# A change to a kernel

A Trainium2 kernel in raw Bass. Each change is traced through the code before it is run; then its result is given, and at the end why.

## The inputs

From the reference program:

~~~python
D_MODEL = 1024
BATCH = 1
SEQ = 256
DEPTH = 2
HEAD_DIM = 64
FOX_HEADS = 4
NSA_HEADS = 6
NSA_KV_HEADS = 2
DSA_HEADS = 6
MIX_WIDTH = (FOX_HEADS + NSA_HEADS + DSA_HEADS) * HEAD_DIM
ROPE_THETA = 10000.0
Q_BLOCK = 128
NSA_Q_BLOCK = 64
CMP_LEN = 32
CMP_STRIDE = 16
CMP_HIDDEN = 2 * HEAD_DIM
SEL_BLOCK = 64
SEL_TOPN = 16
WINDOW = 512
IDX_HEADS = 4
IDX_DIM = 64
DSA_TOPK = 256
N_EXPERTS = 64
N_GROUPS = 8
TOPK_GROUPS = 4
MOE_TOPK = 8
EXPERT_DIM = 256
SHARED_DIM = 256
ROUTED_SCALE = 2.5
MOE_BLOCK = 256
ALPHA = (2 * DEPTH) ** 0.25
BETA = (8 * DEPTH) ** -0.25
LN_EPS = 1e-5
NEG = -1e30
FORCE = 1e6
N_IN = sum(width for _, width in SEGMENTS)
kernel_name = 'hybrid_fox_nsa_dsa_moe_deepnorm'
_drawn_inputs = setup_inputs
def setup_inputs(seed: int = 0) -> dict:
    key = jax.random.key(seed)
    ks = jax.random.split(key, 24)
    def nrm(k, shape, scale):
        return jax.random.normal(k, shape, jnp.float32) * scale
    L = DEPTH
    return {
        'x': nrm(ks[0], (BATCH, SEQ, D_MODEL), 1.0),
        'w_in': nrm(ks[1], (L, D_MODEL, N_IN), D_MODEL ** -0.5),
        'fox_forget_bias': 3.0 + nrm(ks[2], (L, FOX_HEADS), 0.5),
        'cmp_pos_k': nrm(ks[3], (L, CMP_LEN, HEAD_DIM), 0.1),
        'cmp_w1_k': nrm(ks[4], (L, CMP_LEN * HEAD_DIM, CMP_HIDDEN), (CMP_LEN * HEAD_DIM) ** -0.5),
        'cmp_w2_k': nrm(ks[5], (L, CMP_HIDDEN, HEAD_DIM), CMP_HIDDEN ** -0.5),
        'cmp_pos_v': nrm(ks[6], (L, CMP_LEN, HEAD_DIM), 0.1),
        'cmp_w1_v': nrm(ks[7], (L, CMP_LEN * HEAD_DIM, CMP_HIDDEN), (CMP_LEN * HEAD_DIM) ** -0.5),
        'cmp_w2_v': nrm(ks[8], (L, CMP_HIDDEN, HEAD_DIM), CMP_HIDDEN ** -0.5),
        'w_out': nrm(ks[9], (L, MIX_WIDTH, D_MODEL), MIX_WIDTH ** -0.5 * BETA),
        'ln1_g': 1.0 + nrm(ks[10], (L, D_MODEL), 0.01),
        'ln1_b': nrm(ks[11], (L, D_MODEL), 0.01),
        'w_router': nrm(ks[12], (L, D_MODEL, N_EXPERTS), D_MODEL ** -0.5),
        'b_router': nrm(ks[13], (L, N_EXPERTS), 0.01),
        'w_gate': nrm(ks[14], (L, N_EXPERTS, D_MODEL, EXPERT_DIM), D_MODEL ** -0.5),
        'w_up': nrm(ks[15], (L, N_EXPERTS, D_MODEL, EXPERT_DIM), D_MODEL ** -0.5),
        'w_down': nrm(ks[16], (L, N_EXPERTS, EXPERT_DIM, D_MODEL), EXPERT_DIM ** -0.5 * BETA),
        'ws_gate': nrm(ks[17], (L, D_MODEL, SHARED_DIM), D_MODEL ** -0.5),
        'ws_up': nrm(ks[18], (L, D_MODEL, SHARED_DIM), D_MODEL ** -0.5),
        'ws_down': nrm(ks[19], (L, SHARED_DIM, D_MODEL), SHARED_DIM ** -0.5 * BETA),
        'ln2_g': 1.0 + nrm(ks[20], (L, D_MODEL), 0.01),
        'ln2_b': nrm(ks[21], (L, D_MODEL), 0.01),
    }
def setup_inputs(seed=0):
    import zlib
    import numpy as np
    out = dict(_drawn_inputs(seed))
    spreads = {}
    factors = {'cmp_pos_k': 4.265}
    for name, (base, spread) in spreads.items():
        noise = np.random.default_rng([zlib.crc32(name.encode()), seed]).standard_normal(out[name].shape)
        drawn = base * np.exp(spread * noise) if base else spread * noise
        out[name] = jnp.asarray(drawn.astype(out[name].dtype))
    for name, factor in factors.items():
        out[name] = (out[name] * factor).astype(out[name].dtype)
    return out
~~~

## The kernel

This version passes the check below. Parts that the changes do not touch are left out, as marked.

~~~python
import numpy as np
import concourse.bass as bass
from concourse import mybir
from contextlib import ExitStack
F32 = mybir.dt.float32
F32R = mybir.dt.float32r
BF16 = mybir.dt.bfloat16
I32 = mybir.dt.int32
ALU = mybir.AluOpType
ACT = mybir.ActivationFunctionType
AX = mybir.AxisListType.X
P = 128
DEPTH, D, T = 2, 1024, 256
TT = T // P
KD = D // P
HD = 64
# ... lines 17 to 19 left out
PIECE = 256
N_IN_PIECES, N_OUT_PIECES = 11, 4
CROWS = 32
FROWS = 32
RING = 5
STREAM = [("in", c) for c in range(7)] + [("cmp", 0), ("cmp", 1)] + [("in", c) for c in range(7, 11)] + [("out", n) for n in range(4)]
SPLIT_IN = [n for n, (what, c) in enumerate(STREAM) if what == "in" and c >= 2]
SPLIT_OUT = [n for n, (what, c) in enumerate(STREAM) if what == "out"]
SPLIT = SPLIT_IN + SPLIT_OUT
HI_RING = 4
LAST_IN_SLOT = STREAM.index(("in", 10)) % RING
assert LAST_IN_SLOT not in [n % RING for n in SPLIT_OUT]
LO_VECTOR = (2, 3, 6, 14, 15, 16)
LO_POOL = [n for n in SPLIT if n not in LO_VECTOR]
CMP_LEN, CMP_STRIDE = 32, 16
NC = (T - CMP_LEN) // CMP_STRIDE + 1
CPAIRS = CMP_LEN // 2
TOPK = min(256, T // 4)
NE, EF = 64, 256
# ... lines 39 to 41 left out
PAIRS = NE // 2
# ... lines 43 to 49 left out
EW = KD * 2 * EF + (EF // P) * D
EGU = KD * 2 * EF
QUARTERS, HALVES = 4, 2
CHUNKS = QUARTERS + HALVES
# ... lines 54 to 79 left out
class Order:
    def __init__(self, eng, sem):
        self.eng, self.sem, self.n = eng, sem, 0
    def mark(self, ins):
        self.n += 1
        ins.then_inc(self.sem, 1)
    def link(self, ins):
        self.mark(ins)
        self.eng.wait_ge(self.sem, self.n)
    def settle(self):
        if self.n:
            self.eng.wait_ge(self.sem, self.n)
    def restart(self):
        self.settle()
        self.eng.sem_clear(self.sem)
        self.n = 0
def build(nc, x, x_t, first, pieces, rows, small, moe_w, ws, router, lnw, consts, out):
    ctx = ExitStack()
    with ctx:
        at = [(nc.sbuf_base + 63) // 64 * 64]
        def place(name, shape, dt=F32, where=None):
            size = int(np.prod(shape[1:])) * (2 if dt == BF16 else 4)
            size = (size + 31) // 32 * 32
            start = at[0] if where is None else where[0]
            t = nc.alloc_sbuf_tensor_at(name, shape, dt, offset=start)
            if where is None:
                at[0] += size
            else:
                where[0] += size
            return t
        ex = [place(f"expert_weights{s}", [P, CHUNKS, 2, EW // CHUNKS]) for s in range(2)]
        sp_at = [at[0] - 8 * EW]
        hi_ring = place("piece_hi", [P, HI_RING, KD, PIECE], F32R, where=sp_at)
        x_hi = place("x_hi", [P, KD, T], F32R, where=sp_at)
        x_lo = place("x_lo", [P, KD, T], F32R, where=sp_at)
        assert sp_at[0] <= at[0]
        ring_at = at[0]
        piece = [place(f"piece{s}", [P, KD, PIECE]) for s in range(RING)]
        lo_ring = place("piece_lo", [P, RING, KD, PIECE], F32R, where=[ring_at])
        piece_lo = [lo_ring[:, s] for s in range(RING)]
        moe_at, ring_end = [ring_at], at[0]
# ... lines 121 to 126 left out
        assert at[0] - shared_at == EW * 4
        ln_at = at[0]
        prob = place("prob", [P, 2, 2, 3 * P])
        probT = [place("probT0", [P, 2, 3 * P]), place("probT1", [P, 2, 3 * P], where=[shared_at + 4 * 16 * T])]
        c_rows = place("c_rows", [P, 2, T], where=[ln_at + 4 * 2 * 3 * P])
# ... lines 132 to 134 left out
        rtmp = place("rtmp", [P, 2, 3 * P], where=[ln_at])
# ... lines 136 to 166 left out
        assert at[0] <= nc.sbuf_usable_end
        cmask_f = place("cmask_f", [P, P], where=score_at)
        wsh = place("shared_weights", [P, EW], where=[shared_at])
        lnp = place("ln_rows", [P, 2, D], where=[ln_at])
        ra = [route_at]
        wr = place("router_w", [P, KD, NE], where=ra)
        rt = place("route", [P, 5, TT, NE], where=[ln_at + 4 * 2 * D + 0])
        SLOT = 4 * KD * PIECE
        xs1 = [place(f"x_part{j}_1", [P, D], BF16, where=moe_at) for j in range(3)]
        xgT = place("gathered", [P, KD, P], F32, where=moe_at)
        hot = [place(f"hot{s}", [P, TT, 2, SLOTS], BF16, where=moe_at) for s in range(2)]
        h_sb = place("h_sb", [P, EF], F32, where=moe_at)
        hT = place("hT", [P, EF // P, P], F32, where=moe_at)
        sig = place("sig", [P, EF], F32, where=moe_at)
# ... lines 181 to 191 stand in the diff
        gw2 = place("gate_weights", [P, TT, NE, 3], BF16, where=ra)
        gwr = place("gate_rest", [P, NE], F32, where=ra)
        gwp = [place(f"pair_gates{s}", [P, TT, 6], BF16, where=ra) for s in range(2)]
        gslot = place("gate_slot", [P, 2], F32, where=ra)
        flag = place("overflow", [1, 1], I32, where=ra)
        rsm = place("route_small", [P, 40], F32, where=ra)
        slb = place("selected_bits", [P, TT, NE], BF16, where=ra)
        upperb = place("upper_bits", [P, P], BF16, where=ra)
        assert ra[0] <= route_at + 4 * 2 * CPAIRS * CROWS + 4 * PIECE, ra[0] - route_at
        sh_at = [ln_at + 4 * (2 * D + 5 * TT * NE)]
        rest0_at = list(sh_at)
        shT = place("shared_hT", [P, 2, T], F32, where=sh_at)
        shS = place("shared_sig", [P, 2, T], F32, where=sh_at)
        assert sh_at[0] <= route_at
        rest = [place("x_rest0", [P, D], F32, where=rest0_at), place("x_rest1", [P, D], F32, where=[ring_at + 4 * SLOT])]
# ... lines 207 to 213 left out
        def at(s, n, layers_back=0):
            return s, n + (here[0] - layers_back) * per_layer[s]
# ... lines 216 to 219 left out
        piece_ld = [sem(f"piece_loaded{s}", 16 * len(range(s or RING, len(STREAM), RING))) for s in range(RING)]
        gu_ld = [[sem(f"gate_up_quarter{q}_loaded{s}", 16 * PAIRS // 2 - 16 * (q == 0 and s == 0)) for s in range(2)] for q in range(QUARTERS)]
        ahead_ld = sem("quarter_ahead_loaded", 16)
        dn_ld = [[sem(f"down_half{c}_loaded{s}", 16 * PAIRS // 2) for s in range(2)] for c in range(HALVES)]
        small_ld, ln_ld, ws_ld, wr_ld = sem("smalls_loaded", 32), sem("ln_rows_loaded", 32), sem("shared_loaded", 16), sem("router_loaded", 16)
        xt_ps, xt_sb = sem("x_transposed", 8), sem("xT_ready", 8)
        proj = sem("projected", 2 * N_IN_PIECES)
# ... lines 227 to 239 left out
        mix = sem("mixed", 2 * TT)
# ... lines 241 to 258 left out
        main, overs = Sweep("main_", PAIRS), [Sweep(f"over{l}_", 0) for l in range(DEPTH)]
# ... lines 260 to 262 left out
        hi_ready, lo_dve, lo_pool = sem("piece_hi_ready", len(SPLIT)), sem("piece_lo_by_vector", len(LO_VECTOR)), sem("piece_lo_by_gpsimd", len(LO_POOL))
        heads_split = sem("heads_split", KD)
        def piece_count(n):
            return 16 * (n // RING + (n % RING > 0))
# ... lines 267 to 271 left out
        def hi_free(eng, n):
            q = SPLIT.index(n)
            if q >= HI_RING:
                what, c = STREAM[SPLIT[q - HI_RING]]
                assert what == "in"
                eng.wait_ge(*at(proj, 2 * c + 2))
        def flat_piece(t):
            return t[:, :, :].rearrange("p k c -> p (k c)")
        def hi_slot(n):
            return (SPLIT.index(n) - SPLIT.index(SPLIT_OUT[0])) % HI_RING
        def hi_of(n):
            return hi_ring[:, hi_slot(n)]
# ... lines 284 to 306 left out
        def normalised(eng, second, t, layers_back=0):
            eng.wait_ge(*at(ln_done, second * TT + t + 1, layers_back))
        def copy_xT(act, first, t, banks, layers_back=0):
            for g in range(2):
                act.wait_ge(*at(xt_ps, first + 2 * t + g + 1, layers_back))
                act.copy(xT[:, 4 * g:4 * g + 4, t * P:(t + 1) * P], banks[g].rearrange("p (k c) -> p k c", k=4)).then_inc(xt_sb, 1)
        def first_half(eng, layer, half):
            ks = slice(half * KD // 2, (half + 1) * KD // 2)
            return eng.dma_start(piece[0][:, ks, :], first[layer, half].rearrange("p (k c) -> p k c", k=KD // 2)).then_inc(first_piece[half], 16)
        with nc.Block() as block:
            @block.sync
            def _(sp):
                for layer in range(DEPTH):
                    here[0] = layer
                    over, over_ld = overs[layer], over_lds[layer]
                    def of(t):
                        return t[layer:layer + 1]
                    def load_first(to, n, half=None):
                        if n == 0:
                            return first_half(sp, to, half)
                        return sp.dma_start(piece[n][:, :, :], pieces[to, n].rearrange("p (k c) -> p k c", k=KD))
                    def load_piece(n):
                        if n >= RING:
                            what, m = STREAM[n - RING]
                            if what == "in":
                                sp.wait_ge(*at(proj, 2 * m + 2))
                            else:
                                sp.wait_ge(*at(hid, 1))
                        sp.dma_start(piece[n % RING][:, :, :],
                                     of(pieces)[0, n].rearrange("p (k c) -> p k c", k=KD)).then_inc(piece_ld[n % RING], 16)
                    def chunk(pair, j):
                        return of(moe_w)[0, bass.ds(pair, 1), j].rearrange("n p (e c) -> p (n e) c", e=2)
                    def load_chunk(s, j, pair):
                        ld = gu_ld[j] if j < QUARTERS else dn_ld[j - QUARTERS]
                        sp.dma_start(ex[s][:, j, :, :], chunk(pair, j)).then_inc(ld[s], 16)
                    def refill(s, pair, chunks=range(CHUNKS)):
                        for j in chunks:
                            if j < QUARTERS:
                                sp.wait_ge(*at(main.gu, QUARTERS * (pair - 2) + j + 1))
                            else:
                                sp.wait_ge(*at(main.dn, HALVES * (pair - 2) + j - QUARTERS + 1))
                            load_chunk(s, j, pair)
                    if layer == 0:
                        for g in range(2):
                            sp.dma_start(xT[:, 4 * g:4 * g + 4, :], x_t[g]).then_inc(x_ld[g], 16)
                        load_first(0, 1).then_inc(piece_ld[1], 16)
                        sp.dma_start(rope_cs[:, :, :, :], consts["rope"]).then_inc(rope_ld, 16)
                        load_first(0, 2).then_inc(piece_ld[2], 16)
                        sp.dma_start(ident[:, :], consts["ident"]).then_inc(once, 16)
                        load_first(0, 3).then_inc(piece_ld[3], 16)
                        for dst, src in ((cmask_f[:, :], consts["cmask"]), (misc_c[:, :], consts["misc"]), (upper[:, :, :], consts["upper"])):
                            sp.dma_start(dst, src).then_inc(once, 16)
                        load_first(0, 4).then_inc(piece_ld[4], 16)
                    sp.dma_start(smalls[:, :], of(small).rearrange("l p c -> p (l c)")).then_inc(small_ld, 16)
                    sp.dma_start(biases[:, :], of(rows)[0].partition_broadcast(P)).then_inc(small_ld, 16)
                    if layer == 0:
                        sp.dma_start(x_sb[:, :, :], x.rearrange("b (t p) d -> p (b t) d", p=P)).then_inc(rows_ld, 16)
                    for n in range(RING, N_IN_PIECES + 2 + N_OUT_PIECES):
# ... lines 365 to 383 stand in the diff
                    refill(1, 3)
                    refill(0, 4, range(1, CHUNKS))
                    refill(1, 5)
# ... lines 387 to 392 stand in the diff
                        sp.wait_ge(*at(combined, 2 * TT))
                        with sp.Fori(0, ROUNDS - 1) as r:
                            with sp.Fori(0, PAIRS) as n:
                                sp.wait_ge(*at(over.sc, r * PAIRS + n + 1))
                                sp.dma_start(ex[0][:, :, :, :].rearrange("p j e c -> p j (e c)"), of(moe_w)[0, bass.ds(n, 1)].rearrange("n j p c -> p (n j) c")).then_inc(over_ld, 16)
                        sp.wait_ge(*at(over.sc, (ROUNDS - 1) * PAIRS + 1))
                        if layer + 1 < DEPTH:
                            for g in range(2):
                                load_first(layer + 1, 0, g)
                            for n in range(1, RING):
                                load_first(layer + 1, n).then_inc(piece_ld[n], 16)
                    with sp.Else():
                        if layer + 1 < DEPTH:
                            sp.wait_ge(*at(main.gat, 2 * PAIRS))
                            for n in (2, 3):
                                load_first(layer + 1, n).then_inc(piece_ld[n], 16)
# ... lines 409 to 411 left out
                            for n in (1, 4):
                                load_first(layer + 1, n).then_inc(piece_ld[n], 16)
                        else:
                            sp.nop()
                for t in range(TT):
                    for c in range(1 + t):
                        cols = slice(c * 512, (c + 1) * 512) if t else slice(0, D)
                        sp.wait_ge(*at(ln_done, TT + 1 + t + c))
                        sp.dma_start(out[0, t * P:(t + 1) * P, cols], x_sb[:, t, cols]).then_inc(stored, 16)
                sp.wait_ge(stored, 16 * 3)
            @block.tensor
            def _(pe):
                for layer in range(DEPTH):
                    here[0] = layer
                    over, over_ld = overs[layer], over_lds[layer]
                    def three_products(out_, n, t, ks, opens=True):
                        cols = slice(t * P, (t + 1) * P)
                        hi, lo = hi_of(n), piece_lo[n % RING]
                        for k in ks:
                            pe.matmul(out_, x_hi[:, k, cols], hi[:, k, :], start=(k == 0 and opens), stop=False, skip_group_check=True)
                            pe.matmul(out_, x_hi[:, k, cols], lo[:, k, :], start=False, stop=False, skip_group_check=True)
                            mm = pe.matmul(out_, x_lo[:, k, cols], hi[:, k, :], start=False, stop=(k == KD - 1), skip_group_check=True)
                        return mm
                    def project_tile(c, t, ks=range(KD)):
                        n = STREAM.index(("in", c))
                        if t == 0 and ks[0] == 0:
# ... lines 438 to 440 left out
                            else:
                                pe.wait_ge(*at(piece_ld[n % RING], piece_count(n)))
# ... lines 443 to 447 left out
                        else:
                            for k in range(KD):
                                mm = pe.matmul(ps_proj(c, t), xT[:, k, t * P:(t + 1) * P], piece[n % RING][:, k, :],
                                               start=(k == 0), stop=(k == KD - 1))
                        if ks[-1] == KD - 1:
                            mm.then_inc(proj, 1)
# ... lines 454 to 468 left out
                    def pair_dots(b0, b1, tq, tk, more=True):
                        for q, (a, w) in enumerate(((0, P), (P, 2 * P))):
                            for h, b in ((0, b0), (1, b1)):
                                r = slice(h * HD, (h + 1) * HD)
# ... lines 473 to 489 left out
                    def cmp_hidden():
                        pe.wait_ge(*at(c_ready, 2))
                        for kv in range(2):
                            n = STREAM.index(("cmp", kv))
                            pe.wait_ge(*at(piece_ld[n % RING], piece_count(n)))
                        pe.wait_ge(*at(pad_ready, 1))
                        pe.wait_ge(*at(blk_ready, 2))
                        for i in range(CPAIRS):
                            for kv in range(2):
                                n = STREAM.index(("cmp", kv))
                                w1 = piece[n % RING][:, :, :].rearrange("p k c -> p (k c)")
# ... lines 501 to 578 left out
                    def add_values(v):
                        what, u = TURNS[v]
                        pe.wait_ge(*at(pt_sb, v + 1))
                        if what == "unit":
                            kind, o, i = UNITS[u]
                            first, last = kind != "win", kind not in ("slc", "win")
# ... lines 585 to 599 left out
                    def project_first(t, g):
                        for k in range(4 * g, 4 * g + 4):
                            mm = pe.matmul(ps_proj(0, t), xT[:, k, t * P:(t + 1) * P], piece[0][:, k, :], start=(k == 0), stop=(k == KD - 1))
                        if g == 1:
                            mm.then_inc(proj, 1)
# ... lines 605 to 685 left out
                    def out_product(t, c, ks):
                        cols = slice(t * P, (t + 1) * P)
                        first = SPLIT_OUT[2 * c]
# ... lines 689 to 719 left out
                    for k in range(early_k, KD):
                        pe.wait_ge(*at(heads_split, k + 1))
                        for c in range(2):
                            mm = out_product(0, c, (k,))
                            if k == KD - 1:
                                mm.then_inc(mix, 1)
                    for c in range(2):
                        out_product(1, c, range(KD)).then_inc(mix, 1)
# ... lines 728 to 834 left out
                    def step(s, n, i, first=False, last=False, opens=False, part=None, parts_read=0, from_ahead=False):
# ... lines 836 to 846 left out
                        if not last:
                            if not first:
                                pe.wait_ge(*at(main.yl, 2 * n))
                            gather(main, 1 - s, n + 2)
                            pe.wait_ge(*at(main.hotT, n + 1))
                            turn_slots(main, 1 - s)
                        if last:
                            add_back(main, 1 - s, n)
                        turn_h(main, n + 1)
                        if part is not None:
                            shared_part(part)
                        if not first and not last:
                            add_back(main, 1 - s, n, opens=opens)
                        if not last:
                            pe.wait_ge(*at(main.xg, 2 * (n + 2)))
                        down(main, ex[s], n + 1, loaded=[(dn_ld[c][s], 16 * i + 16) for c in range(HALVES)])
                    pe.wait_ge(*at(split_b, TT))
                    pe.wait_ge(*at(split_c, TT))
                    gather(main, 0, 1)
                    for n in range(3):
                        step(n % 2, n, n // 2, first=(n == 0), opens=(n == 1), from_ahead=(n == 2))
# ... lines 868 to 875 left out
                    step(1, PAIRS - 1, PAIRS // 2 - 1, last=True)
                    add_back(main, 1, PAIRS, last=True)
                    more = pe.value_load(flag[0:1, 0:1], min_val=0, max_val=1)
                    with pe.If(more > 0):
                        pe.nop().then_inc(over.sc, 1)
# ... lines 881 to 890 left out
                    with pe.Else():
                        pe.nop()
            @block.scalar
            def _(act):
                own = Order(act, act_own)
                for layer in range(DEPTH):
# ... lines 897 to 902 left out
                    def read_plain(c):
                        for t in range(TT):
                            act.wait_ge(*at(proj, 2 * c + t + 1))
                            ps, slot = ps_proj(c, t), (2 * c + t) % 4
                            if c == 2:
                                act.copy(vbuf[:, t, 0:V_S], ps[:, 0:V_S]).then_inc(out_act, 1)
                            elif c == 6:
                                act.copy(vbuf[:, t, V_F:V_F + PIECE], ps).then_inc(out_act, 1)
                            elif c == 3:
                                act.wait_ge(*at(turned, 2 + t + 1))
                                act.copy(hq[:, slot, 0:P], ps[:, 0:P]).then_inc(hq_act, 1)
                                act.copy(vbuf[:, t, V_S:V_S + P], ps[:, P:2 * P]).then_inc(out_act, 1)
                            else:
                                if c == 5:
                                    act.wait_ge(*at(turned, 4 + t + 1))
                                act.copy(hq[:, slot, :], ps).then_inc(hq_act, 1)
                    def read_turned(c):
                        for t in range(TT):
# ... lines 921 to 923 left out
                            cols = slice(t * P, (t + 1) * P)
                            halves = (slice(0, HD), slice(HD, P))
                            if c == 1:
                                for src, n in ((0, T_IK), (1, T_DK)):
                                    for dst in range(2):
                                        own.mark(act.copy(qkT[halves[dst], n, cols], b[halves[src], 0:P]))
                            elif c in TILE_OF:
                                n = TILE_OF[c]
                                src = b[:, 0:2 * P].rearrange("p (a c) -> p a c", a=2)
                                if c in (4, 7, 10):
                                    own.mark(act.activation(qkT[:, n:n + 2, cols], src, ACT.Copy, scale=SCALE))
                                elif c in (8, 9):
                                    own.mark(act.activation(qkT[:, n, cols], src[:, 0], ACT.Copy, scale=SCALE))
                                    own.mark(act.copy(qkT[:, n + 1, cols], src[:, 1]))
                                else:
                                    own.mark(act.copy(qkT[:, n:n + 2, cols], src))
                            if c in (1, 3):
                                kv, o = (0, P) if c == 1 else (1, 0)
                                lo = 1 if t == 0 else 0
                                for g in range(GRP):
                                    own.mark(act.copy(cmpT[0:HD, kv, g, cols], b[halves[g], o:o + P]))
                                    own.mark(act.copy(cmpT[HD:P, kv, g, t * P + lo - 1:(t + 1) * P - 1], b[halves[g], o + lo:o + P]))
                            own.settle()
                            act.nop().then_inc(turned_out, 1)
# ... lines 948 to 953 left out
                    def misc():
                        own.settle()
# ... lines 956 to 963 left out
                        act.wait_ge(*at(dots_free, 4))
                        if layer == 0:
                            act.wait_ge(once, 16 * 4)
                        for j in range(2):
                            act.activation(c_rows[:, j, :], bank[6][:, 0:T], ACT.Identity, scale=row_mix[:, 2 * j:2 * j + 1],
                                           bias=row_mix[:, 2 * j + 1:2 * j + 2]).then_inc(c_ready, 1)
                    def split_hi(n):
# ... lines 971 to 976 stand in the diff
                    else:
                        act.wait_ge(*at(main.dn, 2 * PAIRS, 1))
                        split_hi(2)
                        deviation(3, (0, 1), 1)
                        split_hi(3)
                        for t in range(TT):
                            copy_xT(act, 4, t, (bank[4 + 2 * t], bank[5 + 2 * t]), 1)
                    for g in range(2):
                        if layer == 0:
                            act.wait_ge(x_ld[g], 16)
                        else:
                            act.wait_ge(*at(xt_sb, 7 + g, 1))
                        act.copy(x_hi[:, 4 * g:4 * g + 4, :], xT[:, 4 * g:4 * g + 4, :]).then_inc(xhi_ready, 1)
                    if layer == 0:
                        split_hi(2)
# ... lines 992 to 1000 stand in the diff
                    relu_dots(0)
                    read_plain(4)
                    relu_dots(1)
                    read_turned(3)
                    split_hi(9)
                    read_plain(5)
                    fox_rows_out()
                    read_turned(4)
                    split_hi(10)
                    read_plain(6)
                    read_turned(5)
                    split_hi(11)
                    def exps(u):
# ... lines 1014 to 1016 left out
                        for h in range(2):
                            for q, (a, w) in enumerate(((0, P), (P, 2 * P))):
                                c = 2 * h + q
                                own.mark(act.activation(prob[:, u % 2, h, a:a + w], bank[score_bank(u) + h][:, a:a + w], ACT.Exp,
                                                        bias=sm_neg[:, u % 2, c:c + 1], accum_out=sm_sum[:, u % 2, c:c + 1]))
                        own.settle()
                        act.nop().then_inc(e_ready, 1)
                    def heads_out(v):
                        what, u = TURNS[v]
                        kind, o, _ = UNITS[u] if what == "unit" else ("cmp", 2 + u, 0)
                        if kind in ("fox", "dsa", "cmp"):
                            act.wait_ge(*at(pv, v + 1))
                            act.copy(xT[:, o, :], head_out(o)).then_inc(o_sb, 1)
                    def probs_out(v):
                        what, u = TURNS[v]
                        act.wait_ge(*at(pt_ps, v + 1))
                        if v >= 2:
                            act.wait_ge(*at(pv, v - 1))
                        if what == "unit":
                            own.mark(act.copy(probT[v % 2][:, :, :], banks[:, 4:6, 0:3 * P]))
                        else:
                            own.mark(act.copy(probT[v % 2][0:NC, :, :].rearrange("p h c -> p (h c)")[:, 0:2 * T], bank[4][0:NC, :]))
                        own.settle()
# ... lines 1040 to 1049 stand in the diff
                    act.wait_ge(*at(hg_ps, 1))
                    act.copy(hgT[:, :], bank[7][:, P:P + 2 * CROWS]).then_inc(hg_sb, 1)
                    probs_out(1)
                    act.wait_ge(*at(kv_ps, 1))
                    act.copy(kcT[:, 0:NC], bank[6][:, 0:NC]).then_inc(kv_sb, 1)
                    act.copy(vc_sb[0:NC, :, :], bank[6][0:NC, 64:64 + P].rearrange("p (g c) -> p g c", g=GRP)).then_inc(kv_sb, 1)
                    split_hi(SPLIT_OUT[1])
                    heads_out(1)
                    read_turned(8)
                    exps(2)
                    read_turned(9)
                    act.wait_ge(*at(sc_sub, 1))
                    act.activation(pc[:, :, :, 0:NC], pc[:, :, :, 0:NC], ACT.Exp).then_inc(sc_exp, 1)
                    split_hi(SPLIT_OUT[2])
                    exps(3)
                    probs_out(2)
# ... lines 1066 to 1073 stand in the diff
                        probs_out(v)
                        heads_out(v - 1)
# ... lines 1076 to 1081 stand in the diff
                        act.activation(rt[:, 0, t, :], bank[5][:, t * NE:(t + 1) * NE], ACT.Sigmoid).then_inc(lg_exp, 1)
                    def split_again(t):
                        act.wait_ge(*at(split_rest, t + 1))
                        act.copy(xs[1][t][:, :], rest[t][:, :]).then_inc(split_b, 1)
                    deviation(1, (0,))
                    split_x(0)
                    copy_xT(act, 0, 0, (bank[4], bank[5]))
                    split_again(0)
# ... lines 1090 to 1102 left out
                    def read_gathered(sw, par, k):
                        act.wait_ge(*at(sw.gat, 2 * k - 1))
                        act.copy(xgT[:, 0:4, :], A[:, :].rearrange("p (k c) -> p k c", k=4)).then_inc(sw.xg, 1)
# ... lines 1106 to 1110 left out
                    def step(s, n, last=False, part=None):
                        sigmoid(main, n + 1)
                        if not last:
                            read_gathered(main, 1 - s, n + 2)
                        if part is not None and part[0] == "up":
                            _, f, t = part
                            act.wait_ge(*at(sh_ps, UPS_DONE[n] + 1))
                            act.copy(shT[:, f - 2, t * P:(t + 1) * P], C[:, 0:P]).then_inc(sh_up, 1)
                        y_high(main, s, n + 1)
                    read_gathered(main, 0, 1)
# ... lines 1121 to 1129 left out
                    step(1, PAIRS - 1, last=True)
# ... lines 1131 to 1138 left out
                    with act.Else():
                        act.nop()
# ... lines 1141 to 1143 left out
            def _(pool):
                own = Order(pool, pool_own)
                G = nc.gpsimd
                for layer in range(DEPTH):
# ... lines 1148 to 1150 left out
                    else:
                        for t in range(TT):
                            normalised(pool, 1, t, 1)
                    G.memset(blkT[:, :, :, GRP * NC:CROWS].rearrange("p a i c -> p (a i) c"), 0.0).then_inc(pad_ready, 1)
                    def split_lo(n):
                        pool.wait_ge(*at(hi_ready, SPLIT.index(n) + 1))
                        for k in range(KD):
                            own.mark(G.tensor_tensor(piece_lo[n % RING][:, k, :], piece[n % RING][:, k, :],
                                                     hi_of(n)[:, k, :].bitcast(F32), ALU.subtract))
                        own.settle()
                        pool.nop().then_inc(lo_pool, 1)
                    for n in LO_POOL:
                        split_lo(n)
                    pool.wait_ge(*at(proj, 2 * N_IN_PIECES))
# ... lines 1165 to 1168 left out
                    quarters = [slice(q * 256, (q + 1) * 256) for q in range(4)]
                    for t in range(TT):
                        pool.wait_ge(*at(split_a, t + 1))
                        for cols in quarters:
                            own.mark(G.tensor_tensor(rest[t][:, cols], x_sb[:, t, cols], xs[0][t][:, cols], ALU.subtract))
                        own.settle()
                        pool.nop().then_inc(split_rest, 1)
                        pool.wait_ge(*at(split_b, t + 1))
                        for cols in quarters:
                            own.mark(G.tensor_tensor(xs[2][t][:, cols], rest[t][:, cols], xs[1][t][:, cols], ALU.subtract))
                        own.settle()
                        pool.nop().then_inc(split_c, 1)
# ... lines 1181 to 1184 left out
            def _(dve):
                own = Order(dve, dve_own)
                V = nc.vector
                for layer in range(DEPTH):
                    here[0] = layer
                    over = overs[layer]
                    def rotate(c, tiles=range(TT)):
                        for t in tiles:
                            j = 2 * TURNED.index(c) + t
                            slot = (2 * c + t) % 4
                            dve.wait_ge(*at(proj, 2 * c + t + 1))
# ... lines 1196 to 1207 left out
                            dve.nop().then_inc(out_dve, 1)
                            own.link(V.tensor_tensor(hq[:, slot, :], hq[:, slot, :], rope_tmp[:, :], ALU.add))
                            dve.nop().then_inc(hq_dve, 1)
# ... lines 1211 to 1228 left out
                    def index_sum(i):
                        for h in range(2):
# ... lines 1231 to 1239 left out
                            dve.nop().then_inc(dots_free, 1)
# ... lines 1241 to 1255 left out
                    def blocks(kv):
# ... lines 1257 to 1259 left out
                        half = CMP_STRIDE // 2
# ... lines 1261 to 1267 left out
                        dve.nop().then_inc(blk_ready, 1)
                    def split_lo(n):
                        dve.wait_ge(*at(hi_ready, SPLIT.index(n) + 1))
                        V.tensor_tensor(flat_piece(piece_lo[n % RING]), flat_piece(piece[n % RING]),
                                        flat_piece(hi_of(n)).bitcast(F32), ALU.subtract).then_inc(lo_dve, 1)
# ... lines 1273 to 1281 left out
                    if layer == 0:
# ... lines 1283 to 1287 left out
                        dve.nop().then_inc(masks_ready, 1)
# ... lines 1289 to 1294 left out
                    def maxima(u):
# ... lines 1296 to 1301 left out
                        dve.nop().then_inc(m_ready, 1)
                    gv = gates[:, :, :].rearrange("p t (b g r) -> p b r g t", b=3, g=GRP)
                    def normalise(u):
# ... lines 1305 to 1316 left out
                        dve.nop().then_inc(p_ready, 1)
# ... lines 1318 to 1354 left out
                    dve.nop().then_inc(sc_sub, 1)
# ... lines 1356 to 1363 left out
                    def split_out(i, half):
                        n, cols = SPLIT_OUT[i], slice(half * SLOT // 8, (half + 1) * SLOT // 8)
                        dve.wait_ge(*at(hi_ready, SPLIT.index(n) + 1))
# ... lines 1367 to 1375 left out
                    for u in range(4, NU):
# ... lines 1377 to 1379 left out
                        if u in (6, 8):
                            own.settle()
                            dve.nop().then_inc(lo_dve, 1)
# ... lines 1383 to 1391 left out
                    def add_sublayer(t, c, sublayer):
                        xx = x_sb[:, t, c * 512:(c + 1) * 512]
                        own.link(V.scalar_tensor_tensor(xx, xx, ALPHA, sublayer, ALU.mult, ALU.add))
                        own.mark(V.bn_stats(ln_s[:, t, c * 6:c * 6 + 6], xx))
                    def centre(second, t, cols):
                        dve.wait_ge(*at(ln_ld, 16 * (second + 1)))
                        xx = x_sb[:, t, cols]
                        own.mark(V.scalar_tensor_tensor(xx, xx, ln_s[:, t, 12:13], lnp[:, 0, cols], ALU.subtract, ALU.mult))
                    def stretch(t, cols):
                        own.settle()
                        xx = x_sb[:, t, cols]
                        V.scalar_tensor_tensor(xx, xx, ln_s[:, t, 18:19], lnp[:, 1, cols], ALU.mult, ALU.add).then_inc(ln_done, 1)
                    whole, halves = slice(0, D), (slice(0, 512), slice(512, D))
                    def deviations(second, tiles):
                        own.settle()
                        for t in tiles:
                            own.mark(V.bn_aggr(ln_s[:, t, 12:14], ln_s[:, t, 0:12]))
                        own.settle()
# ... lines 1410 to 1423 left out
                    for t in range(TT):
                        for c in range(2):
                            dve.wait_ge(*at(mix, 2 * t + c + 1))
# ... lines 1427 to 1432 left out
                    for t in range(TT):
                        dve.wait_ge(*at(lg_exp, t + 1))
                        own.link(V.tensor_tensor(sb[:, t, :], sg[:, t, :], biases[:, FOX:FOX + NE], ALU.add))
                        for g in range(NGRP):
                            own.mark(V.max(best[:, t, g * 8:(g + 1) * 8], sb[:, t, g * 8:(g + 1) * 8]))
                        own.settle()
# ... lines 1439 to 1449 left out
                    dve.nop().then_inc(sel_ready, 1)
# ... lines 1451 to 1461 left out
                    def pair_gates(par, n):
                        own.link(V.tensor_copy(gwp[par][:, :, :].rearrange("p t (e h) -> p t e h", e=2), gw2[:, :, bass.ds(n * 2, 2), :]))
                    def one_hot(sw, par, n):
                        V.tensor_tensor(hot[par][:, :, :, :], iota1.unsqueeze(1).unsqueeze(1).broadcast_to([P, TT, 2, SLOTS]),
                                        rk[:, :, bass.ds(n * 2, 2)].unsqueeze(3).broadcast_to([P, TT, 2, SLOTS]), ALU.is_equal).then_inc(sw.hot, 1)
# ... lines 1467 to 1469 left out
                    def read_hotT(sw, par, k):
                        dve.wait_ge(*at(sw.gts, k))
                        own.mark(V.tensor_copy(hotT[par][:, :], R_hot))
                        for q in range(2 * TT):
                            rows_, e = slice(q * SLOTS, (q + 1) * SLOTS), q % 2
                            own.mark(V.tensor_reduce(gslot[rows_, par:par + 1], R[rows_, P + 3 * e:P + 3 * e + 3], AX, ALU.add))
                        own.settle()
                        dve.nop().then_inc(sw.hotT, 1)
# ... lines 1478 to 1480 left out
                        V.tensor_tensor(h_sb[:, :], sig[:, :], C[:, EF:2 * EF], ALU.mult).then_inc(sw.h, 1)
                    def read_hT(sw, k):
                        dve.wait_ge(*at(sw.ht_ps, k))
                        V.tensor_copy(hT[:, :, :].rearrange("p f c -> p (f c)"), R[:, T:T + EF]).then_inc(sw.ht, 1)
                    def y_low(sw, par, k):
                        for c in range(2):
                            dve.wait_ge(*at(sw.yh, 2 * k + (c - 1)))
                            V.scalar_tensor_tensor(y_lo[:, c * 512:(c + 1) * 512], (A, B)[c][:, :], gslot[:, par:par + 1],
                                                   y_hi[:, c * 512:(c + 1) * 512].bitcast(F32), ALU.mult, ALU.subtract).then_inc(sw.yl, 1)
# ... lines 1490 to 1496 stand in the diff
                        read_hT(main, n + 1)
                        if not last:
                            if not first:
                                dve.wait_ge(*at(main.sc, n))
                            read_hotT(main, 1 - s, n + 2)
                        y_low(main, s, n + 1)
# ... lines 1503 to 1508 stand in the diff
                    own.link(V.tensor_reduce(rsm[:, 0:TT], gw, AX, ALU.add))
                    own.link(V.reciprocal(rsm[:, 2:2 + TT], rsm[:, 0:TT]))
                    read_gathered(main, 0, 1)
                    for t in range(TT):
                        gate_parts(t)
                    pair_gates(0, 0)
                    dve.wait_ge(*at(ranks, 2))
                    own.link(V.tensor_reduce(rsm[0:1, 8:9], bank[7][0:1, T:T + TT * NE], AX, ALU.max))
                    own.link(V.tensor_scalar(flag[0:1, 0:1], rsm[0:1, 8:9], float(SLOTS) + 0.5, None, ALU.is_gt))
                    dve.nop().then_inc(routed_ready, 1)
                    read_hotT(main, 0, 1)
                    step(0, 0, first=True)
                    with dve.Fori(0, PAIRS // 2 - 1) as i:
                        step(1, 2 * i + 1)
                        step(0, 2 * i + 2)
                    more = dve.value_load(flag[0:1, 0:1], min_val=0, max_val=1)
                    step(1, PAIRS - 1, last=True)
                    dve.wait_ge(*at(main.sc, PAIRS - 1))
                    own.restart()
                    with dve.If(more > 0):
                        with dve.Fori(0, ROUNDS - 1) as r:
# ... lines 1530 to 1532 left out
                            with dve.Fori(0, PAIRS) as n:
                                k = r * PAIRS + n + 1
                                dve.wait_ge(*at(over.sc, k))
                                pair_gates(0, n)
                                one_hot(over, 0, n)
# ... lines 1538 to 1544 left out
                    with dve.Else():
                        dve.nop()
# ... lines 1547 to 1552 left out
                    for cols in halves if layer == DEPTH - 1 else (whole,):
                        centre(1, 1, cols)
                        stretch(1, cols)
def shape_constants():
    i = np.arange(P)
    tok = np.arange(T)
    half = HD // 2
    inv = np.float32(10000.0) ** (-np.arange(half, dtype=np.float32) * np.float32(2.0 / HD))
# ... lines 1561 to 1564 left out
    last = np.arange(NC) * CMP_STRIDE + CMP_LEN - 1
    vis = last[None, :] <= tok[:, None]
    cvis = np.zeros((T, 16), np.float32)
    cvis[:, :NC] = np.where(vis, 0.0, NEG)
# ... lines 1569 to 1572 left out
    return {
        "ident": np.eye(P, dtype=np.float32),
        "cmask": np.where(i[None, :] <= i[:, None], 0.0, NEG).astype(np.float32),
        "upper": (tok[:, None] <= tok[None, :]).astype(np.float32).reshape(TT, P, T).transpose(1, 0, 2).copy(),
# ... lines 1577 to 1579 left out
    at, off = {}, 0
# ... lines 1581 to 1583 left out
        at[name] = np.arange(off, off + width)
# ... lines 1585 to 1599 left out
def lay_out(inputs):
    g = {k: np.asarray(v) for k, v in inputs.items()}
    L = DEPTH
    def by_partition(w):
        return w.reshape(L, -1, P, w.shape[-1]).transpose(0, 2, 1, 3)
    npieces = N_IN_PIECES + 2 + N_OUT_PIECES
    pieces = np.zeros((L, npieces, P, KD, PIECE), np.float32)
    w_in = by_partition(g["w_in"])
    for c, cols in enumerate(column_order()):
        n = STREAM.index(("in", c))
        pieces[:, n, :, :, :len(cols)] = w_in[:, :, :, cols]
# ... lines 1611 to 1617 left out
    first = pieces[:, 0].reshape(L, P, 2, -1).transpose(0, 2, 1, 3)
# ... lines 1619 to 1622 left out
    lnw = np.stack([np.concatenate([g["ln1_g"], g["ln1_b"]], 1), np.concatenate([g["ln2_g"], g["ln2_b"]], 1)], 1)
    def expert(gate, up, down):
        n = gate.shape[0]
        o = np.empty((n, P, EW), np.float32)
# ... lines 1627 to 1633 left out
    return {
        "x": g["x"], "x_t": g["x"].reshape(T, 2, KD // 2, P).transpose(1, 3, 2, 0), "first": first, "pieces": pieces.reshape(L, npieces, P, KD * PIECE), "rows": rows, "small": small,
# ... lines 1636 to 1652 left out
~~~

## The check

Each version is built for the chip and then run in the instruction-level simulator with its race detector on. The run must end, and the outputs must be finite and agree with the reference within bounds. A version can fail by a data race, a semaphore race, a deadlock, NaN or inf, wrong values, a read of memory that it has not written, or a refusal by the build. The simulator fills memory that was never written with NaN and refuses most reads of bytes that still belong to an earlier tile.

## Change 1, to the kernel above

~~~diff
--- before.py
+++ after.py
@@ -181,11 +181,12 @@
         hotT = [place(f"hotT{s}", [P, P], F32R, where=moe_at) for s in range(2)]
         assert moe_at[0] <= ring_at + LAST_IN_SLOT * SLOT
         moe_at[0] = ring_at + LAST_IN_SLOT * SLOT
+        ahead = place("first_quarter_ahead", [P, 2, EW // CHUNKS], F32, where=moe_at)
+        moe_at[0] = ring_at + 3 * SLOT
         xs0 = [place(f"x_part{j}_0", [P, D], BF16, where=moe_at) for j in range(3)]
-        assert moe_at[0] <= ring_at + (LAST_IN_SLOT + 1) * SLOT
+        assert moe_at[0] <= ring_at + 4 * SLOT
         xs = [[xs0[j], xs1[j]] for j in range(3)]
-        moe_at[0] = ring_at + 3 * SLOT
-        ahead = place("first_quarter_ahead", [P, 2, EW // CHUNKS], F32, where=moe_at)
+        moe_at[0] = ring_at + 4 * SLOT
         y_hi = place("y_hi", [P, D], F32R, where=moe_at)
         y_lo = place("y_lo", [P, D], F32R, where=moe_at)
         assert moe_at[0] <= ring_end
@@ -365,19 +366,19 @@
                         load_piece(n)
                     for j in range(CHUNKS):
                         load_chunk(0, j, 0)
+                    sp.wait_ge(*at(proj, 2 * N_IN_PIECES))
+                    sp.dma_start(ahead[:, :, :], chunk(2, 0)).then_inc(ahead_ld, 16)
                     sp.wait_ge(*at(o_sb, 8))
                     sp.dma_start(lnp[:, :, :].rearrange("p a d -> p (a d)"),
                                  of(lnw)[0, 0].partition_broadcast(P)).then_inc(ln_ld, 16)
                     sp.dma_start(wr[:, :, :].rearrange("p k e -> p (k e)"), of(router)[0]).then_inc(wr_ld, 16)
                     sp.dma_start(wsh[:, :], of(ws)[0]).then_inc(ws_ld, 16)
+                    sp.wait_ge(*at(mix, 2 * TT - 1))
+                    for j in range(2):
+                        load_chunk(1, j, 1)
                     sp.wait_ge(*at(mix, 2 * TT))
-                    for j in range(CHUNKS):
+                    for j in range(2, CHUNKS):
                         load_chunk(1, j, 1)
-                    sp.dma_start(ahead[:, :, :], chunk(2, 0)).then_inc(ahead_ld, 16)
-                    for t in range(TT):
-                        normalised(sp, 0, t)
-                    sp.dma_start(lnp[:, :, :].rearrange("p a d -> p (a d)"),
-                                 of(lnw)[0, 1].partition_broadcast(P)).then_inc(ln_ld, 16)
                     sp.wait_ge(*at(main.gu, 1))
                     load_chunk(0, 0, 4)
                     refill(0, 2, range(1, CHUNKS))
@@ -387,6 +388,10 @@
                     with sp.Fori(3, PAIRS // 2) as i:
                         for s in range(2):
                             refill(s, 2 * i + s)
+                    for t in range(TT):
+                        normalised(sp, 0, t)
+                    sp.dma_start(lnp[:, :, :].rearrange("p a d -> p (a d)"),
+                                 of(lnw)[0, 1].partition_broadcast(P)).then_inc(ln_ld, 16)
                     sp.wait_ge(*at(routed_ready, 1))
                     more = sp.value_load(flag[0:1, 0:1], min_val=0, max_val=1)
                     with sp.If(more > 0):
@@ -971,6 +976,14 @@
                         act.wait_ge(*at(piece_ld[n % RING], piece_count(n)))
                         hi_free(act, n)
                         act.copy(flat_piece(hi_of(n)), flat_piece(piece[n % RING])).then_inc(hi_ready, 1)
+                    def split_last_hi(half):
+                        n, cols = SPLIT_OUT[3], slice(half * SLOT // 8, (half + 1) * SLOT // 8)
+                        act.wait_ge(*at(piece_ld[n % RING], piece_count(n)))
+                        hi_free(act, n)
+                        own.mark(act.copy(flat_piece(hi_of(n))[:, cols], flat_piece(piece[n % RING])[:, cols]))
+                        if half:
+                            own.settle()
+                            act.nop().then_inc(hi_ready, 1)
                     if layer == 0:
                         for g in range(2):
                             first_half(act, 0, g)
@@ -992,9 +1005,9 @@
                         split_hi(3)
                     read_turned(0)
                     split_hi(4)
-                    split_hi(5)
                     read_plain(2)
                     read_turned(1)
+                    split_hi(5)
                     misc()
                     read_plain(3)
                     split_hi(6)
@@ -1040,10 +1053,10 @@
                         act.nop().then_inc(pt_sb, 1)
                     exps(0)
                     split_hi(12)
+                    probs_out(0)
                     act.wait_ge(*at(gelu_u, 1))
                     act.activation(hgelu[:, 1, :], hgelu[:, 1, :], ACT.Exp, scale=1.0).then_inc(gelu_e, 1)
                     split_hi(SPLIT_OUT[0])
-                    probs_out(0)
                     exps(1)
                     heads_out(0)
                     read_turned(7)
@@ -1066,8 +1079,9 @@
                     probs_out(3)
                     exps(4)
                     probs_out(4)
-                    split_hi(SPLIT_OUT[3])
+                    split_last_hi(0)
                     read_turned(10)
+                    split_last_hi(1)
                     for v, (what, u) in list(enumerate(TURNS))[5:]:
                         if what == "unit" and u + 1 < NU:
                             exps(u + 1)
@@ -1076,6 +1090,7 @@
                     heads_out(len(TURNS) - 1)
                     def split_x(t):
                         normalised(act, 0, t)
+                        act.wait_ge(*at(mix, 2 * TT - 1 + t))
                         act.copy(xs[0][t][:, :], x_sb[:, t, :]).then_inc(split_a, 1)
                     def router_out(t):
                         act.wait_ge(*at(logits, t + 1))
@@ -1490,7 +1505,8 @@
                     def step(s, n, first=False, last=False):
                         if not last:
                             pair_gates(1 - s, n + 1)
-                            one_hot(main, 1 - s, n + 1)
+                            if not first:
+                                one_hot(main, 1 - s, n + 1)
                         silu(main, n + 1)
                         if not last:
                             read_gathered(main, 1 - s, n + 2)
@@ -1503,6 +1519,7 @@
                         own.restart()
                     own.restart()
                     one_hot(main, 0, 0)
+                    one_hot(main, 1, 1)
                     dve.wait_ge(*at(sh_exp, 1))
                     s_all = shS[:, :, :].rearrange("p f c -> p (f c)")
                     V.tensor_tensor(s_all, s_all, bank[6], ALU.mult).then_inc(sh_gate, 1)
~~~

### Trace

1. The hunks, in order.
- Layout: `ahead` moves to ring slot 2, `xs0` to slot 3; `y_hi`/`y_lo` are pinned to slot 4.
- SP: the `ahead` load moves up behind `proj` 22. `ex[1]` chunks 0 and 1 load at `mix` 3, the others at `mix` 4.
- SP: the second `lnp` load moves behind the refill loop.
- ACT: new `split_last_hi` in two halves; `split_hi(5)` moves after `read_turned(1)`; `probs_out(0)` moves before the `gelu_u` wait; piece 16 is split around `read_turned(10)`.
- ACT: `split_x` gains a wait on `mix` 3+t.
- DVE: `one_hot` is skipped in the first step, and `one_hot(main, 1, 1)` is issued before the sweep.

2. Layout in bytes. SLOT = 4·8·256 = 8192. EW = 8·512 + 2·1024 = 6144, so `ahead` is 2·1024·4 = 8192 B, exactly slot 2. `("in", 10)` has index 12, and 12 % 5 = 2. `xs0` takes 3·2048 = 6144 B of slot 3, and the assert holds. `y_hi` and `y_lo` take 4096 B each, ending at the end of slot 4, which is `ring_end`. The low tiles `xs1` to `hotT` need 6144+4096+512+1024·3+1024 = 14848 B, within two slots. There is no refusal here.

3. Does the early `ahead` load overwrite something live? Slot 2 last holds piece 12 and its in-place low part. Its readers are ACT `split_hi(12)`, Pool `split_lo(12)` and the two projections of c=10. `sp.wait_ge(*at(proj, 2 * N_IN_PIECES))` follows both projections, which consumed the high and low parts. No out piece uses slot 2: 13 to 16 sit in 3, 4, 0, 1. Closed by that wait. The next layer loads slots 2 and 3 after `main.gat` 64, past pair 2's use of `ahead` and all gathers from `xs0`.

4. `ex[1]` chunks at `mix` 3. `sp_at` starts at `at[0] - 8 * EW`, and one `ex` is 6·8192 = 49152 = 8·EW bytes, so chunks 0 to 3 lie on `hi_ring` slots 0 to 3, chunk 4 on `x_hi`, chunk 5 on `x_lo`. `first = SPLIT_OUT[2 * c]` gives c=0 the pieces 13 and 14, high slots 0 and 1. `mix` 3 is `out_product(1, 0, ...)`, after all t=0 products. The Trainium skill's page "TensorE: Matmul & The Clock Gate" says matmuls start and complete in program order, so slots 0 and 1 are then free. The remaining product c=1 reads high slots 2 and 3 and `x_hi`/`x_lo`; chunks 2 to 5 wait for `mix` 4. Sound, as far as the printed head of `out_product` shows.

5. `xs0` in slot 3 replaces piece 13's low part. LayerNorm of t=0 only implies `mix` 2, which would be too early; the added `act.wait_ge(*at(mix, 2 * TT - 1 + t))` waits for 3 at t=0. At t=1 it waits for 4, covering `xs1` over slot 0 (piece 15). Pool's and ACT's writes of the other parts follow `split_a`. Closed.

6. Second `lnp` load after the loop. Its waits on `ln_done` are met before the sweep. Its consumer is `centre(1, ...)` after the sweep, waiting for `ln_ld` 32. The refills depend on `main.gu` and `main.dn`, not on that load, so no cycle arises. `rt` starts at `ln_at + 4*2*D`, past `lnp`.

7. ACT order. `split_hi(5)` has SPLIT index 3, so `hi_free` waits for nothing. Projection 5 reuses projection 3's parity of banks, which are read later still by `read_plain(3)`; delaying the split costs time only. `split_last_hi` waits for piece 16 and, through index 12−4 = 8, `proj` 22; `hi_ready` rises once, after `own.settle()`, in the former order. The copy uses legal slices of 1024 elements.

8. `probs_out(0)` before `gelu_u`: it waits for `pt_ps` 1, which needs DVE's `normalise(0)`. Were DVE to wait for `gelu_e` ahead of `normalise(0)`, a cycle would form. The relevant DVE lines (1318 to 1354) and PE lines are left out, so this stays undecided.

9. `one_hot`. Before the change the first DVE step ran `pair_gates(1, 1)` with `own.link`, a completed write of `gwp[1]`, and then `one_hot(main, 1, 1)`, which raised `main.hot` to 2. Thus `hot` ≥ 2 covered both `hot[1]` and `gwp[1]`. Now `one_hot(main, 1, 1)` runs right after `one_hot(main, 0, 0)`, well before `pair_gates(1, 1)`. Total increments stay 32, and `rk` is as ready as for pair 0, so `hot[1]` itself is fine. What now orders `gwp[1]`?

10. DVE sequence: `hot`=1, `hot`=2, `pair_gates(0, 0)`, `routed_ready`, `read_hotT(main, 0, 1)` giving `hotT`=1, then step(0, 0): `pair_gates(1, 1)`, `silu` giving `h`=1, and so on. `gwp[0]` is covered before `routed_ready`.

11. PE sequence in step(0, 0): the gate/up part (some lines left out), then `gather(main, 1, 2)`, `pe.wait_ge(*at(main.hotT, n + 1))` with value 1, and `turn_slots(main, 1)`. DVE reads its product from `R[..., P + 3*e ...]`, the per-slot gates, after `gts`; those can only come from `gwp[1]` multiplied by the hot matrix. `turn_slots` receives no pair number, so a per-pair count inside it is unlikely; `gather` has k=2 and can wait for `hot` 2, already true. The `yl` wait is skipped at `first`.

12. Could another DVE signal cover it? `hotT` 1 is raised immediately before `pair_gates(1, 1)`, not after. `h` 1 follows it, but it is waited for in `turn_h`, which PE issues after `turn_slots`. `xg` values for pair 2 come later still. So PE's read of `gwp[1]` and DVE's `tensor_copy` into it are both released around `hotT`=1 with no edge between them.

13. Middle trip: step(1, 1) does `pair_gates(0, 2)` then `one_hot(main, 0, 2)`, `hot`=3, still covering its gates. The last step skips both. Only pair 1 is exposed, once per layer. In layer 0 the stale bytes would be unwritten or other data, but the missing order comes first.

14. Weighing: the layout, chunk and `mix` moves close. The remaining doubts are the hidden cycle of step 8 and the unprinted body of `turn_slots`. The strongest finding is the unordered write and read of `gwp[1]`, since the `hot` increment that published it now precedes it. The forecast is a data race on the second pair's gates.

Verdict before the run: it fails with a data race (chance of passing: 19 in 100).

### Result

The version failed with a data race.

~~~text
RaceCondition: Single-core race (core 0)
READ(pair_gates1_123) without proper synchronization with prior op WRITE(pair_gates1_123) which is DVE instruction #293, but this READ is only synchronized with DVE instructions through #292.
Prior Instruction I-9726 : DVE TensorCopy out=[dt.bfloat16@pair_gates1_123_set:[[12, 128], [1, 12]]] in=[dt.bfloat16@gate_weights_120_set+6:[[384, 128], [192, 2], [1, 6]]]  update:S[vector_order]++1
Current Instruction I-1944 :  PE Matmult wait:S[main_hotT_ready]>=1 out=[dt.float32@banks_set+3712:[[4096, 64], [1, 6]]] in=[dt.bfloat16@pair_gates1_123_set:[[12, 128], [1, 6]], dt.bfloat16@hot1_108_set:[[128, 128], [1, 64]]] start_tensor_calc=True stop_tensor_calc=True tile_size=(128, 64) tile_position=(0, 0) 
~~~

## Trying a fix

Steps 9 to 12 found it: I-1944, PE's matmul in `turn_slots(main, 1)`, waits only for `main_hotT_ready` 1, covering DVE through #292, while I-9726, `pair_gates(1, 1)`, is #293. That write must precede `hotT` 1; beside `pair_gates(0, 0)`, `gw2` is ready and the early one-hot stays.

~~~diff
--- before.py
+++ after.py
@@ -1504,8 +1504,7 @@
                                                    y_hi[:, c * 512:(c + 1) * 512].bitcast(F32), ALU.mult, ALU.subtract).then_inc(sw.yl, 1)
                     def step(s, n, first=False, last=False):
-                        if not last:
+                        if not first and not last:
                             pair_gates(1 - s, n + 1)
-                            if not first:
-                                one_hot(main, 1 - s, n + 1)
+                            one_hot(main, 1 - s, n + 1)
                         silu(main, n + 1)
                         if not last:
@@ -1530,4 +1529,5 @@
                         gate_parts(t)
                     pair_gates(0, 0)
+                    pair_gates(1, 1)
                     dve.wait_ge(*at(ranks, 2))
                     own.link(V.tensor_reduce(rsm[0:1, 8:9], bank[7][0:1, T:T + TT * NE], AX, ALU.max))
~~~

`own.link` completes the `gwp[1]` write before `read_hotT(main, 0, 1)` raises `hotT` to 1, so PE's existing wait covers it. Later pairs keep gates before `one_hot`. The number of `hot` increments and of gate copies is unchanged, and `gwp[1]` is a buffer of its own beside `gwp[0]`. The remaining risk is a later fault, in the sweep or in layer 1, hidden by this one; it looks small. Chance of passing: 86 in 100.

The patched version passed the check.

The run confirms that the missing order was the gate copy, and no second fault showed; the patched version was not run on a chip. It cures the fault and keeps the early one-hot. It gives up the gate copy's place after `hotT` 1: the copy now stands ahead of `routed_ready`. The cause places I-1944 in `turn_slots`, whose body is left out, so that is an inference. The overflow sweep's printed lines keep gates before `one_hot`.

## Why change 1 failed

The increment that a reader awaits must follow the write that it reads; the rule comes from the message and the code. Before the change `pair_gates(1, 1)`, linked, stood ahead of `one_hot(main, 1, 1)`, so `main.hot` = 2 published both.

On a chip (not run), PE could multiply stale or half-written gates into `R`, from which DVE reads them into `gslot`. The Trainium skill's big-picture page calls unsynchronised access between engines a real hazard.

The trace in hindsight. The forecast was right, by the right cause; steps 9 to 12 decided it and hold. Recounts hold: 14848 B of low tiles (the message's row of 128 elements makes each `hot` tile 256 B), 49152 B per `ex`, 32 `hot` increments. Step 11 inferred the unprinted body of `turn_slots`; the message bears out a matmul that reads the second pair's gates together with `hot[1]`. Step 4 partly rested on the left-out body of `out_product`. Step 8's open cycle through `probs_out(0)` stands unchanged in the patched version, which passed, so the simulator met no deadlock there. Nothing of the moved layout and loads failed there either.

To carry over. When a semaphore-raising instruction is moved earlier in its engine's program, list every earlier write that its increment also published, such as the gates copied just before the one-hot. Check that each such write still precedes an increment that its reader awaits, directly or through a chain of waits.
